# A change to a kernel

A Trainium2 kernel in raw Bass. Each change is traced through the code before it is run; then its result is given, and at the end why.

## The inputs

From the reference program:

~~~python
D_MODEL = 1024
BATCH = 1
SEQ = 512
DEPTH = 1
D_MIX = D_MODEL
ATTN_WIDTH = D_MIX // 2
SSM_WIDTH = D_MIX - ATTN_WIDTH
QK_NOPE_DIM = 128
QK_ROPE_DIM = 64
V_HEAD_DIM = 128
N_ATTN_HEADS = ATTN_WIDTH // V_HEAD_DIM
Q_RANK = D_MODEL // 4
KV_RANK = D_MODEL // 8
ROPE_THETA = 10000.0
Q_BLOCK = 128
SSM_GROUP_CH = 16
SSM_GROUPS = SSM_WIDTH // SSM_GROUP_CH
SSM_STATE = 64
DT_MIN = 1e-3
DT_MAX = 1e-1
EPS = 1e-6
SPLITS = (Q_RANK, KV_RANK, QK_ROPE_DIM, ATTN_WIDTH, SSM_WIDTH, SSM_WIDTH)
D_IN = sum(SPLITS)
DEPTH_2 = 2
HEAD_DIM = 64
N_NSA_HEADS = 8
N_NSA_KV = 2
NSA_GROUP = N_NSA_HEADS // N_NSA_KV
N_FOX_HEADS = 8
MIX_WIDTH = (N_NSA_HEADS + N_FOX_HEADS) * HEAD_DIM
N_BRANCH = 3
CMP_LEN = 32
CMP_STRIDE = 16
CMP_HIDDEN = 256
SEL_BLOCK = 64
SEL_TOPK = 16
WINDOW = 512
SEL_Q_BLOCK = 32
ROPE_THETA_2 = 500000.0
ROPE_DIMS = HEAD_DIM // 4
D_FF = 4 * D_MODEL
NORM_EPS = 1e-6
NEG_INF = -1e30
FORCED_SCORE = 1e4
NSA_Q_COLS = N_NSA_HEADS * HEAD_DIM
def setup_inputs(seed=0):
    out = dict(first_inputs(seed))
    for name, value in second_inputs(seed + 1).items():
        if name != "x":
            out[name + "_2"] = value
    return out
def setup_inputs(seed=0):
    import zlib
    import numpy as np
    out = dict(_drawn_inputs(seed))
    spreads = {}
    factors = {'s5_lam_re': 200.0,
     'b_glu': 8.0,
     'b_nsa_gate_2': 36.326,
     'cmp_pos_k_2': 8.0,
     'cmp_b1_k_2': 64.0,
     'cmp_b2_k_2': 200.0,
     'cmp_b1_v_2': 8.0,
     'cmp_b2_v_2': 6.528,
     's5_lam_im': 24.896,
     's5_log_dt': 26.168,
     's5_b_re': 34.376,
     's5_b_im': 34.432,
     's5_c_re': 34.008,
     's5_c_im': 34.472}
    for name, (base, spread) in spreads.items():
        noise = np.random.default_rng([zlib.crc32(name.encode()), seed]).standard_normal(out[name].shape)
        drawn = base * np.exp(spread * noise) if base else spread * noise
        out[name] = __import__('jax').numpy.asarray(drawn.astype(out[name].dtype))
    for name, factor in factors.items():
        out[name] = (out[name] * factor).astype(out[name].dtype)
    return out
~~~

## The kernel

This version passes the check below. Parts that the changes do not touch are left out, as marked.

~~~python
from contextlib import ExitStack
from collections import namedtuple
import numpy as np
import concourse.bass as bass
from concourse import mybir
F32 = mybir.dt.float32
F32R = mybir.dt.float32r
I32 = mybir.dt.int32
ALU = mybir.AluOpType
ACT = mybir.ActivationFunctionType
AX_X = mybir.AxisListType.X
P = 128
SEQ = 512
D = 1024
T = SEQ // P
KD = D // P
EPS = 1e-6
Q_RANK, KV_RANK, ROPE1 = 256, 128, 64
H1, NOPE, VD = 4, 128, 128
WIDE = 512
G, CH, ST = 32, 16, 64
L = 8
NC = SEQ // L
NQ, GQ = 4, 8
SCALE1 = float(NOPE + ROPE1) ** -0.5
# ... lines 26 to 39 left out
NS = 8
# ... lines 41 to 105 left out
    def __init__(self, name, slots, pieces, used, at=None):
        self.name, self.slots, self.at = name, slots, at
# ... lines 108 to 127 left out
DQ = 2 * GQ
NK = L + 1
def one_units(a, unit, colblock, quad, t_blocks, sem):
# ... lines 131 to 135 left out
    quad("ga", [((0, 512), t_blocks(w, (c_ga, c_ga + 512)))], sem.ga_ps, T)
# ... lines 137 to 141 left out
    unit("uq", 4, pieces, sem.latent_ps, 6)
    unit("ukv", 1, [(None, a["w_ukv"][0])], sem.latent_ps, 17)
# ... lines 144 to 146 left out
def build(nc, a, out, first=True, second=True):
# ... lines 148 to 160 left out
    with ExitStack() as ctx:
        sem = namedtuple("Semaphores", names)(*[ctx.enter_context(nc.semaphore("s_" + n)) for n in names])
# ... lines 163 to 166 left out
        psum = ctx.enter_context(nc.psum_tensor("ps", [P, 8, 512], F32))
        ps = [psum[:, b, :] for b in range(8)]
# ... lines 169 to 172 left out
        WR = sb("WR", NS, 1024)
        ident, swap2 = sb("ident", P), sb("swap2", P)
# ... lines 175 to 189 left out
        at_ff = nc.sbuf_base
# ... lines 191 to 194 left out
        at_BIG = nc.sbuf_base
        BIG = sb("BIG", BIGW)
        def parts(name, byte, *free):
            return nc.alloc_sbuf_tensor_at(name, [P, *free], F32R, offset=byte)
        HT_R, WR_R = parts("HT_R", at_HT, KD, SEQ), parts("WR_R", at_WR, NS, 1024)
# ... lines 200 to 214 left out
        U_ALL = [BIG[:, n:n + 1792] for n in (4096, 5888, 26368)]
        A21_ = carve(3584, 2, 256)
        uT_hi, uT_lo = parts("uT_hi", at_BIG, FG, SEQ), parts("uT_lo", at_BIG + 4 * 4096, FG, SEQ)
        Y = carve(8192, T, D)
# ... lines 219 to 256 left out
        def unit(name, slots, pieces, sema, value, at=None):
            units.append(Unit(name, slots, pieces, (sema, value), at))
        def colblock(name, w, c, n, sema, value, at=None):
            unit(name, 1, [((0, n), t_blocks(w, (c, c + n)))], sema, value, at)
# ... lines 261 to 264 left out
        B1 = int(first)
        if second:
            for l in range(DEPTH):
                w = a["w_in_2"][l]
                at = 0
# ... lines 270 to 316 left out
        by_name, at, owner, loads = {}, 0, [None] * NS, [0] * NS
# ... lines 318 to 333 left out
        def arrived(pe, name):
            u = by_name[name]
            pe.wait_ge(wring[u.slot], u.landed)
            return slots(u)
# ... lines 338 to 347 left out
        def parts_of(l, j):
# ... lines 349 to 354 left out
            parts = hi, WR_R[:, u.slot + i, :], WR[:, u.slot + i, :]
            if width is not None:
                parts = [WH_N1[:, j, :, :]] + [v.rearrange("p (k c) -> p k c", c=512)[:, :, 0:width] for v in parts[1:]]
            return u, *parts
        def split_hi(act, l, j):
# ... lines 360 to 367 left out
            nc.scalar.activation(hi, whole, ACT.Copy).then_inc(sem.w_hi, 1)
        def split_lo(eng, l, j):
            u, hi, lo, whole = parts_of(l, j)
            eng.wait_ge(sem.w_hi, NSPLIT * l + j + 1)
            nc.vector.tensor_tensor(lo, whole, hi.bitcast(F32), ALU.subtract).then_inc(sem.w_lo, 1)
# ... lines 373 to 380 left out
        def up_hi(act, l, f):
            u, hi, lo, whole = up_parts(l, f)
            act.wait_ge(wring[u.slot], u.landed)
            if f == 5:
                act.wait_ge(sem.post_y, 8 * (B1 + 2 * l + 1))
            elif f >= 6:
                act.wait_ge(sem.up_ps, NF * l + f - 1)
            nc.scalar.activation(hi, whole, ACT.Copy).then_inc(sem.w_hi, 1)
        def up_lo(dve, l, f):
            u, hi, lo, whole = up_parts(l, f)
            dve.wait_ge(sem.w_hi, NSPLIT * l + up_number(f) + 1)
            nc.vector.tensor_tensor(lo, whole, hi.bitcast(F32), ALU.subtract).then_inc(sem.w_lo, 1)
# ... lines 393 to 395 left out
        def down_hi(act, l, i):
# ... lines 397 to 402 left out
            nc.scalar.activation(hi, whole, ACT.Copy).then_inc(sem.w_hi, 1)
        def down_lo(dve, l, i):
            u, hi, lo, whole = down_parts(l, i)
            dve.wait_ge(sem.w_hi, NSPLIT * l + J_DOWN + i + 1)
            nc.vector.tensor_tensor(lo, whole, hi.bitcast(F32), ALU.subtract).then_inc(sem.w_lo, 1)
# ... lines 408 to 412 left out
        def step_hi(act, l, n):
# ... lines 414 to 417 left out
            nc.scalar.activation(H2[i][:], WR[:, u.slot, 512:1024], ACT.Copy).then_inc(sem.w_hi, 1)
            act.wait_ge(sem.t_sum, N_SUM * l + (n + 2 if n else 1))
            nc.scalar.activation(WH_MLP[2 * i + 1][:], T_ALL[i], ACT.Copy).then_inc(sem.w_hi, 1)
        def step_sums(dve, l, n):
# ... lines 422 to 427 left out
            nc.vector.tensor_tensor(t[:, 768:1024], b[:, 2, :], t[:, 512:768], ALU.subtract).then_inc(sem.t_sum, 1)
# ... lines 429 to 435 left out
        def step_lo_sums(dve, l, n):
            i = n % 2
            dve.wait_ge(sem.w_hi, NSPLIT * l + step_number(n) + 2)
            nc.vector.tensor_tensor(WH_MLP[2 * i][:], T_ALL[i], WH_MLP[2 * i + 1][:].bitcast(F32), ALU.subtract).then_inc(sem.w_lo, 1)
# ... lines 440 to 474 left out
        def norm_transpose(pe, v, t):
            pe.wait_ge(sem.xn, T * v + t + 1)
            for half in range(2):
                if v == 0 and t == 3 and half == 1:
                    pe.wait_ge(sem.cols_ready, 1)
# ... lines 480 to 508 left out
        def norm_hi(act, v, low, t):
            for i in (2 * t, 2 * t + 1):
                hi, _, whole = norm_parts(low, i)
                act.wait_ge(sem.x_gained, 8 * (v - 1) + i + 1)
                nc.scalar.activation(hi, whole, ACT.Copy).then_inc(sem.x_hi, 1)
        def norm_lo(pool, v, low, t):
            for i in (2 * t, 2 * t + 1):
                hi, lo, whole = norm_parts(low, i)
                pool.wait_ge(sem.x_hi, 8 * (v - 1) + i + 1)
                nc.gpsimd.tensor_tensor(lo, whole, hi.bitcast(F32), ALU.subtract).then_inc(sem.hT, 1)
# ... lines 519 to 622 left out
        def dve_link(ins, eng=nc.vector):
            chains["dve"] += 1
            ins.then_inc(sem.dve_chain, 1)
            eng.wait_ge(sem.dve_chain, chains["dve"])
# ... lines 627 to 634 left out
        if first:
            GA, GS = carve(0, T, WIDE), carve(2048, T, WIDE)
            ZT = carve(4096, 4, SEQ)
            YP = carve(6144, T, WIDE)
            ZN = postg[:].rearrange("p (a n) -> p a n", a=2)
            UT = carve(9216, G, NC)
            W1 = carve(11264, DQ, P)
            M3 = carve(13312, DQ, NK * CH)
            U8 = BIG[0:NC, 11264:11264 + G * P].rearrange("p (g n) -> p g n", g=G)
            M1 = carve(15616, DQ, L * CH)
            KT = BIG[0:CH, 11264:11264 + GQ * 240].rearrange("p (g n) -> p g n", g=GQ)
            TMP = BIG[:, 17664:17664 + 1152]
            TT = carve(18816, GQ, P)
            CC, SS_ = carve(19840, DQ, NC), carve(20864, DQ, NC)
            SA, SV = carve(21888, DQ, NC), carve(22912, DQ, NC + 1)
            B1_, B2_ = carve(23952, DQ, CH), carve(24208, DQ, CH)
            BB, BW = carve(24464, DQ, CH), carve(24720, DQ, CH)
            C1_, C2_ = carve(27904, 2, P), carve(25216, 2, P)
            CN = carve(25472, 4, P)
            AR, AI = carve(25984, NK, DG), carve(26560, NK, DG)
# ... lines 655 to 658 left out
            CRE_CRES, NCIM_CIM = BIG[:, 24976:25104], BIG[:, 28240:28368]
            DT_ = BIG[0:CH, 28368:28400]
            DK = BIG[0:CH, 28400:28528].rearrange("p (g n) -> p g n", g=GQ)
            DECAY = BIG[:, 28528:28592]
            CRE, CRES, NCIM, CIM = CRE_CRES[:, 0:DG], CRE_CRES[:, DG:], NCIM_CIM[:, 0:DG], NCIM_CIM[:, DG:]
            B12, BBW, CCSS = BIG[:, 23952:24464], BIG[:, 24464:24976], BIG[:, 19840:21888]
            W_LOW, W_HIGH = BIG[:, 4096:4864], BIG[:, 27136:27904]
            TN = nc.alloc_sbuf_tensor_at("TN", [P, DQ * NC], F32, offset=at_ff)[:].rearrange("p (g c) -> p g c", g=DQ)
            DEC = [BIG[:, 8192:8704], nc.alloc_sbuf_tensor_at("DEC1", [P, GQ * NC], F32, offset=at_ff + 4 * 1024)[:]]
# ... lines 668 to 674 stand in the diff
            QR, V1 = carve(12288, 2, SEQ), carve(13312, T, WIDE)
            COS1, SIN1 = BIG[:, 15360:15872], BIG[:, 15872:16384]
            O1 = carve(16384, T, WIDE)
            PR1, PT1 = carve(18432, 2, SEQ), carve(19456, 2, SEQ)
            YG, GT_ = carve(20480, T, WIDE), carve(22528, 4, SEQ)
            GTMP, BGLU = carve(24576, 2, WIDE), BIG[:, 25600:26112]
            ANG, ROT = carve(26112, 2, SEQ), carve(27136, 2, SEQ)
            POS = BIG[:, 8704:8704 + 512].bitcast(I32)
            JUNK1 = BIG[:, 28160:28672]
            MIX1_LO = parts("MIX1_LO", at_BIG, KD, SEQ)
            WO_HI = [parts(f"WO_HI{i}", at_BIG + 4 * at, 1024)
                     for i, at in enumerate((12288, 15360, 5120, 24576, 6144, 7168, 13312, 14336))]
            WO_ORDER = ((0, 2), (0, 3), (1, 2), (1, 3), (0, 0), (0, 1), (1, 0), (1, 1))
            KRT = ZT[:, 3, :]
            JUNK_Z = hidr[:].rearrange("p a b c d -> p (a b c d)")[:, 0:256]
            col = sb("col", 8)
            rows1 = sb("rows1", P, parts=R_NORM)
            swap1 = sb("swap1", P)
            ass, ams, ars = sb("ass", 2, T), sb("ams", T), sb("ars", 2, T)
        def one_params_dma(queue):
# ... lines 695 to 701 left out
            queue.dma_start(DROW, a["s5_d"][0].rearrange("(g h) -> g h", h=CH)).then_inc(sem.par_in, 16)
        def one_bc_dma(act, q):
# ... lines 704 to 707 left out
            for d in range(2):
                re, im = (a[n][0, d, gs_].rearrange("g p h -> p g h") for n in ("s5_b_re", "s5_b_im"))
                for dst, parts in ((B1_, (re, im)), (B2_, (im, re))):
                    for o in range(2):
                        act.dma_start(dst[ST * o:ST * o + ST, GQ * d:GQ * d + GQ, :], parts[o]).then_inc(sem.bc_in, 16)
                re, im = (a[n][0, d, gs_].rearrange("g h p -> (g h) p") for n in ("s5_c_re", "s5_c_im"))
                for order, parts in enumerate(((re, im), (im, re))):
                    for o in range(2):
                        act.dma_start(CN[:, 2 * order + d, ST * o:ST * o + ST], parts[o]).then_inc(sem.bc_in, 16)
        N_BC, N_PAR = 16 * 2 * 8, 16 * 8
        BANK_GS, BANK_ZA, BANK_GA = (6, 7, 2, 3), (6, 7, 2, 3), (6, 7, 2, 6)
        def one_pe(pe):
# ... lines 720 to 723 left out
            for i in range(2):
                nc.tensor.transpose(ps[6][:, DG * i:DG * i + DG], LAM[:, i, :], ident[0:DG, 0:DG])
            nc.tensor.transpose(ps[6][0:CH, P:P + G], DROW, ident[0:G, 0:G]).then_inc(sem.par_ps, 1)
# ... lines 727 to 746 left out
            def ga(m, k_from=0, k_to=KD):
                if k_from == 0:
                    pe.wait_ge(*((sem.znT, 1), (sem.znT, 2), (sem.znT, 3), (sem.ga, 1))[m])
                natural("ga", BANK_GA[m], m, 512, sem.ga_ps, k_from, k_to)
# ... lines 751 to 755 left out
            for b in range(4):
                for g in range(8):
                    last = nc.tensor.transpose(ps[b][:, NC * g:NC * g + NC], U8[:, 8 * b + g, :], ident[0:NC, 0:NC])
# ... lines 759 to 794 left out
            ga(0, 0, 2)
            s5_pe_taps(pe, 2)
            ga(0, 2, 8)
            zT(3)
            ga(1)
            ga(2, 0, 4)
            s5_pe_outputs(pe, 2)
            s5_pe_c(pe, 3)
            s5_pe_front(pe, 3, 0)
            ga(2, 4, 6)
            s5_pe_front(pe, 3, 1)
            ga(2, 6, 8)
            s5_pe_states(pe, 3)
# ... lines 808 to 813 stand in the diff
            attention_pe(pe)
            mix_pe(pe)
        def s5_pe_c(pe, q):
            pe.wait_ge(sem.bc_in, N_BC * (q + 1))
            if q:
                pe.wait_ge(sem.tap_sb, q)
            for j in range(4):
                last = nc.tensor.transpose(ps[4][:, P * j:P * j + P], CN[:, j, :], ident[:])
            last.then_inc(sem.cT_ps, 1)
        def s5_pe_front(pe, q, d):
            pe.wait_ge(sem.m1, 2 * q + d + 1)
            if q:
                pe.wait_ge(sem.turned, 4 * q)
            for b in (2 * d, 2 * d + 1):
                if d:
                    pe.wait_ge(sem.w1T, 4 * q + b - 1)
                for j in range(4):
                    last = nc.tensor.transpose(ps[b % 2][:, P * j:P * j + P], M1[:, 4 * b + j, :], ident[:])
                last.then_inc(sem.m1T_ps, 1)
        def s5_pe_states(pe, q):
            for d in range(2):
                pe.wait_ge(sem.w1T, 4 * q + 3 + d)
                for g in range(GQ):
                    u = UT[:, GQ * q + g, :]
                    last = nc.tensor.matmul(ps[d][:, NC * g:NC * g + NC], W1[:, GQ * d + g, :], u[:, ::-1] if d else u,
                                            start=True, stop=True)
                last.then_inc(sem.st_ps, 1)
        def s5_pe_taps(pe, q):
# ... lines 842 to 844 left out
            for b in range(2):
                for part in range(3):
                    for j in range(4):
                        g = 4 * b + j
                        rows = slice(32 * j, 32 * j + CH)
                        lo, hi = ps[4][rows, 240 * b:240 * b + P], ps[4][rows, 240 * b + P:240 * b + 240]
                        if part == 0:
                            last = nc.tensor.matmul(lo, BB[:, GQ + g, :], M3[:, GQ + g, CH:NK * CH], start=True, stop=True)
                        elif part == 1:
                            last = nc.tensor.matmul(lo[:, P - CH:P], BB[:, g, :], M3[:, g, 0:CH], start=False, stop=True,
                                                    skip_group_check=True)
                        else:
# ... lines 857 to 886 stand in the diff
                pe.wait_ge(sem.geT, m + 1)
                if m == 0:
                    pe.wait_ge(sem.rq, 2)
                    pe.wait_ge(sem.rope_done, 3)
                for k in range(4):
# ... lines 892 to 919 stand in the diff
                else:
                    pe.wait_ge(sem.rq, r)
                nc.tensor.matmul(ps[ROPE_BANK[r]][:], swap1[:], KRT if r == 0 else QR[:, r - 1, :], start=True, stop=True)\
                    .then_inc(sem.latent_ps, 1)
# ... lines 924 to 930 stand in the diff
        def attention_pe(pe):
            pe.wait_ge(sem.geT, T)
            pe.wait_ge(sem.v1, T)
            pe.wait_ge(sem.score_lo, 2 * H1 + 1 + H1)
            for u in range(NU1 + 4):
                if u < NU1:
                    h, m = u // T, u % T
                    if u >= 3:
                        pe.wait_ge(sem.a_exp, u - 2)
                    tok = slice(P * m, P * m + P)
                    product(ps[u % 3][:], [QN_R[:, h, tok], QN_LO[:, h, tok]], [KN_R[:, h, :], KN_LO[h]], True, False)
# ... lines 942 to 946 left out
                if 0 <= w < NU1:
# ... lines 948 to 952 left out
                    for b in range(T):
                        last = nc.tensor.transpose(ps[3 + w % 2][:, P * b:P * b + P], PR1[:, w % 2, P * b:P * b + P], ident[:])
                    last.then_inc(sem.a_pT_ps, 1)
                if u in SSM_TURN:
# ... lines 957 to 960 left out
                    for k in range(4):
                        last = nc.tensor.transpose(ps[7][:, P * k:P * k + P], YG[:, m, P * k:P * k + P], ident[:])
                    last.then_inc(sem.m1ix_ps, 1)
                w = u - 3
                if 0 <= w < NU1:
# ... lines 966 to 969 left out
                    for b in range(T):
                        last = nc.tensor.matmul(ps[5 + h % 2][:, P * m:P * m + P], PT1[:, w % 2, P * b:P * b + P],
                                                V1[:, b, P * h:P * h + P], start=(b == 0), stop=(b == T - 1))
# ... lines 973 to 978 left out
        def wo_hi(act, i):
            hi, lo, whole, u = wo_parts(i)
            act.wait_ge(wring[u.slot], u.landed)
            nc.scalar.activation(hi, whole, ACT.Copy).then_inc(sem.mix1_act, 1)
        def wo_lo(pool, i):
            hi, lo, whole, u = wo_parts(i)
            pool.wait_ge(sem.mix1_act, WO_HI_COUNT[i])
            nc.gpsimd.tensor_tensor(lo, whole, hi.bitcast(F32), ALU.subtract).then_inc(sem.wo_lo, 1)
        def mix1_parts(v, m, k0):
            return v[:, k0:k0 + 4, :].rearrange("p k (c i) -> p k i c", i=L)[:, :, 2 * m:2 * m + 2, :]
        def mix1_hi(act, i, bank, row, k0):
            act.wait_ge(sem.m1ix_ps, i + 1)
            dst = mix1_parts(HT_R, i % T, k0)
            for k in range(4):
                last = nc.scalar.activation(dst[:, k, :, :], ps[bank][:, P * k:P * k + P].rearrange("p (i c) -> p i c", i=2), ACT.Copy,
                                            scale=cols[:, row + k:row + k + 1])
            last.then_inc(sem.mix1_act, 1)
        def mix_pe(pe):
# ... lines 997 to 1007 left out
            pe.wait_ge(sem.a_o, H1 - 1)
# ... lines 1009 to 1025 left out
        TT2 = nc.vector.tensor_tensor
# ... lines 1027 to 1055 left out
        def one_params(dve):
            (LR, LI, TH, ER, SN, CS_, DEN, T1, T2), UC, US, EA = one_params_names()
            dve.wait_ge(sem.trig, NK + 2)
# ... lines 1059 to 1094 left out
        def one_phases(dve):
# ... lines 1096 to 1118 left out
            nc.vector.memset(DEC[1][:, 0::NC], 0.0).then_inc(sem.par, 1)
# ... lines 1120 to 1184 left out
        def s5_scans(dve, q):
# ... lines 1186 to 1191 left out
            TT2(flat(TN), flat(SA), flat(TN), ALU.add).then_inc(sem.turned, 2)
            dve.wait_ge(sem.turned, 4 * q + 2)
# ... lines 1194 to 1196 left out
        def s5_main(dve, q):
            of = lambda v, d: v[:, GQ * d:GQ * d + GQ, :]
            states = lambda d: SV[:, GQ * d:GQ * d + GQ, 1 - d:NC + 1 - d]
# ... lines 1200 to 1207 left out
            for d in range(2):
                TT2(rotated(d), rotated(d), of(TN, d), ALU.subtract).then_inc(sem.turned, 1)
            dve.wait_ge(sem.turned, 4 * q + 4)
        def one_dve(dve):
# ... lines 1212 to 1223 left out
            nc.vector.memset(SV[:, 0:GQ, 0:1], 0.0)
            nc.vector.memset(SV[:, GQ:DQ, NC:NC + 1], 0.0)
            s5_taps_basis(dve, 0)
            s5_phases(dve, 0)
            copy_cols(dve)
            for q in range(NQ):
                s5_scans(dve, q)
                if q + 1 < NQ:
                    s5_b_bar(dve, q + 1)
                s5_main(dve, q)
                if q + 1 < NQ:
                    s5_weights(dve, q + 1)
                    s5_taps_basis(dve, q + 1)
# ... lines 1237 to 1255 stand in the diff
                    TT2(KR_HL[:, 1, :], KRT, KR_HL[:, 0, :].bitcast(F32), ALU.subtract).then_inc(sem.score_lo, 1)
                    return
                for i in range(2):
                    h, half, other = 2 * r - 2 + i, slice(64 * i, 64 * i + 64), slice(64 - 64 * i, 128 - 64 * i)
                    dve.wait_ge(sem.score_hi, 2 * H1 + 2 + h)
                    TT2(QS[other, h, :], QR[half, r - 1, :], QS[half, h, :].bitcast(F32), ALU.subtract).then_inc(sem.score_lo, 1)
            for r in range(3):
                raw = KRT if r == 0 else QR[:, r - 1, :]
                b = ROPE_BANK[r]
                dve.wait_ge(sem.latent_ps, 2 * H1 + 2 + r + 1)
# ... lines 1266 to 1278 stand in the diff
                dve.wait_ge(sem.glu_ps, m + 1)
                if m >= 2:
                    dve.wait_ge(sem.glu_y, m - 1)
                TT2(GTMP[:, m % 2, :], ps[4 + m][:], BGLU, ALU.add).then_inc(sem.glu_x, 1)
                if m >= 1:
                    glu_gate(dve, m - 1)
            glu_gate(dve, T - 1)
            for u in range(NU1 + 4):
                if u < NU1:
# ... lines 1288 to 1297 left out
                if 4 <= u < 4 + T:
                    m = u - 4
                    dve.wait_ge(sem.mixer_rstd, m + 1)
                    nc.vector.scalar_tensor_tensor(YG[:, m, :], YG[:, m, :], ars[:, 0, m:m + 1], GS[:, m, :], ALU.mult, ALU.mult)\
# ... lines 1302 to 1305 left out
                if z >= 0 and z % 4 == 3:
# ... lines 1307 to 1311 left out
                    for m in range(T):
                        last = TS(O1[:, m, P * h:P * h + P], ps[5 + h % 2][:, P * m:P * m + P], r[:, m:m + 1], None, ALU.mult)
                        if m == T - 1 or h == H1 - 1:
# ... lines 1315 to 1322 left out
        def mix1_copy(dve, i, bank, row, k0):
            dve.wait_ge(sem.at_o if k0 == 0 else sem.ssm_o, T)
            dve.wait_ge(sem.mix1_act, MIX1_HI_COUNT[i])
            hi, lo = mix1_parts(HT_R, i % T, k0), mix1_parts(MIX1_LO, i % T, k0)
            for k in range(4):
                last = nc.vector.scalar_tensor_tensor(lo[:, k, :, :], ps[bank][:, P * k:P * k + P].rearrange("p (i c) -> p i c", i=2),
                                                      cols[:, row + k:row + k + 1], hi[:, k, :, :].bitcast(F32), ALU.mult, ALU.subtract)
            last.then_inc(sem.m1ix, 1)
        def glu_gate(dve, m):
            dve.wait_ge(sem.glu_s, m + 1)
            TT2(YG[:, m, :], YG[:, m, :], GTMP[:, m % 2, :], ALU.mult).then_inc(sem.glu_y, 1)
        def one_act(act, post_gain):
# ... lines 1335 to 1342 left out
            for k in range(NK):
                nc.scalar.activation(EA[:, k, :], ER, ACT.Exp, scale=float(k)).then_inc(sem.trig, 1)
            nc.scalar.activation(DT_, ps[6][0:CH, P:P + G], ACT.Copy).then_inc(sem.dt_e, 1)
# ... lines 1346 to 1357 left out
            def phases_head(q):
                act.wait_ge(sem.par, 2)
                if q:
                    act.wait_ge(sem.turned, 4 * q)
                mine = lambda v: four(v)[:, :, GQ * q:GQ * q + GQ, :]
                nc.scalar.activation(four(CC)[:, :, :, 0:8], mine(C8), ACT.Copy)
                nc.scalar.activation(four(SS_)[:, :, :, 0:8], mine(S8), ACT.Copy).then_inc(sem.tables, 1)
# ... lines 1365 to 1373 left out
            def turned_c(q):
# ... lines 1375 to 1378 left out
                nc.scalar.activation(C2_.rearrange("p a n -> p (a n)"), ps[4][:, 256:512], ACT.Copy, scale=-1.0).then_inc(sem.cT, 1)
            def weights_turned(q, d):
                for b in (2 * d, 2 * d + 1):
                    act.wait_ge(sem.m1T_ps, 4 * q + b + 1)
                    if q and b == 0:
                        act.wait_ge(sem.st_ps, 2 * q)
                        act.wait_ge(sem.toep, 128 * q)
                    nc.scalar.activation(W1[:, 4 * b:4 * b + 4, :], ps[b % 2][:].rearrange("p (g n) -> p g n", g=4), ACT.Copy)\
                        .then_inc(sem.w1T, 1)
            def states_turned(q):
                for d in range(2):
                    act.wait_ge(sem.st_ps, 2 * q + d + 1)
                    if q:
                        act.wait_ge(sem.turned, 4 * q)
                    src = ps[d][:].rearrange("p (g c) -> p g c", g=GQ)
                    nc.scalar.activation(TN[0:ST, GQ * d:GQ * d + GQ, :], src[ST:P], ACT.Copy)
                    nc.scalar.activation(TN[ST:P, GQ * d:GQ * d + GQ, :], src[0:ST], ACT.Copy, scale=-1.0).then_inc(sem.turn_sb, 1)
            def sums_turned(q, d):
# ... lines 1397 to 1399 left out
                nc.scalar.activation(TN[ST:P, GQ * d:GQ * d + GQ, :], src[0:ST], ACT.Copy, scale=-1.0).then_inc(sem.turn_sb, 1)
            def taps_out(q):
# ... lines 1402 to 1405 left out
                last.then_inc(sem.tap_sb, 1)
            def toeplitz(q):
# ... lines 1408 to 1410 left out
                for i in range(L):
                    c = CH * (L - 1 - i)
                    act.dma_start(TT[CH * i:CH * i + CH, :, :], KT[:, :, c:c + P]).then_inc(sem.toep, 16)
            def outputs(q):
# ... lines 1415 to 1421 left out
                last.then_inc(sem.yp, 1)
# ... lines 1423 to 1425 left out
            def ga(m):
                act.wait_ge(sem.ga_ps, m + 1)
                nc.scalar.activation(GA[:, m, :], ps[BANK_GA[m]][:], ACT.Silu).then_inc(sem.ga, 1)
            def za(m):
# ... lines 1430 to 1442 left out
                nc.scalar.activation(z[:, 256:384], src[:, 256:384], ACT.Copy, scale=zrs[:, m, 1:2]).then_inc(sem.zn, 1)
            def zT(m):
                act.wait_ge(sem.znT_ps, m + 1)
                src = ps[BANK_ZA[m]]
                for k in range(4):
                    last = nc.scalar.activation(ZT[:, k, P * m:P * m + P], src[:, P * k:P * k + P], ACT.Copy,
                                                scale=cols[:, R_QN + k:R_QN + k + 1] if k < 3 else 1.0)
                last.then_inc(sem.znT, 1)
            turned_c(0)
            for b in range(4):
                act.wait_ge(sem.uT_ps, b + 1)
                nc.scalar.activation(UT[:, 8 * b:8 * b + 8, :], ps[b][:].rearrange("p (g c) -> p g c", g=8), ACT.Copy).then_inc(sem.uT, 1)
# ... lines 1455 to 1496 left out
            ga(0)
            phases_head(3)
            outputs(2)
            ga(1)
# ... lines 1501 to 1504 left out
            decays(3)
            ga(2)
            taps_out(3)
            toeplitz(3)
            sums_turned(3, 0)
            sums_turned(3, 1)
            ga(3)
            outputs(3)
# ... lines 1513 to 1545 stand in the diff
            for u in range(NU1):
                act.wait_ge(sem.a_min, u + 1)
                if u >= 2:
                    act.wait_ge(sem.a_pT_ps, u - 1)
                nc.scalar.activation(PR1[:, u % 2, :], ps[u % 3][:], ACT.Exp, bias=mn[:, u % 4:u % 4 + 1], scale=-1.0,
                                     accum_out=rs[:, u:u + 1]).then_inc(sem.a_exp, 1)
                if 1 <= u <= T:
                    m = u - 1
                    act.wait_ge(sem.glu_y, m + 1)
                    if m:
                        act.wait_ge(sem.mixer_sq, m)
                    nc.scalar.activation(JUNK1, YG[:, m, :], ACT.Square, accum_out=ass[:, 0, m:m + 1]).then_inc(sem.mixer_sq, 1)
# ... lines 1558 to 1564 left out
            for m in range(T):
                act.wait_ge(sem.a_o, H1 + m)
# ... lines 1567 to 1577 left out
        def one_pool(pool):
# ... lines 1579 to 1585 left out
            def taps(q):
                pool.wait_ge(sem.dt_e, 2)
                pool.wait_ge(sem.tap_sb, q + 1)
                pool_link(nc.gpsimd.tensor_tensor(DK, ident[0:CH, None, 0:CH].to_broadcast([CH, GQ, CH]),
                                                  DT_[:, GQ * q:GQ * q + GQ, None].to_broadcast([CH, GQ, CH]), ALU.mult))
                nc.gpsimd.tensor_tensor(KT[:, :, P - CH:P], KT[:, :, P - CH:P], DK, ALU.add).then_inc(sem.taps, 1)
# ... lines 1592 to 1932 left out
        def two_act(act, l, post_gain):
# ... lines 1934 to 1939 left out
            def evacuate(n):
# ... lines 1941 to 1956 left out
                else:
                    dst, scale = (fq, -SCALE2) if n < 20 else (fk, 1.0)
# ... lines 1959 to 1980 left out
            nc.scalar.activation(gx[:], gx[:], ACT.Exp, scale=-1.0).then_inc(sem.gate_e, 1)
# ... lines 1982 to 1986 left out
            nc.scalar.activation(ffm[:], ffm[:], ACT.Exp, scale=-1.0).then_inc(sem.ff_part, 1)
# ... lines 1988 to 2015 left out
            def mix_hi(k):
# ... lines 2017 to 2019 left out
                copy(HT_R[:, k, :], HL_MIX[0][:, k, :]).then_inc(sem.mixT_hi, 1)
            for u in range(NU2 + 4):
# ... lines 2022 to 2024 left out
                for o in range(2):
                    if u < NU2:
# ... lines 2027 to 2032 left out
                        nc.scalar.activation(PR[u % 4][:, o, 0:w], s_bank(u, o)[:, 0:w], ACT.Exp, bias=mn[:, i:i + 1],
                                             scale=-1.0, accum_out=rs[:, 2 * u + o:2 * u + o + 1]).then_inc(sem.s_exp, 1)
# ... lines 2035 to 2073 left out
            def pair_hi(p):
                act.wait_ge(sem.u_act, N_ACT * l + 5 * p + 3)
                nc.scalar.activation(U_HI[p % 3][:, 0:768], U_ALL[p % 3][:, 0:768], ACT.Copy).then_inc(sem.u_act, 1)
            def pair_hi_sums(p):
                pair_summed(act, p)
                nc.scalar.activation(U_HI[p % 3][:, 768:1792], U_ALL[p % 3][:, 768:1792], ACT.Copy).then_inc(sem.u_act, 1)
# ... lines 2080 to 2144 left out
        def two_dve(dve, l):
# ... lines 2146 to 2294 left out
            def first_pair_sums():
                part = lambda i: U_ALL[0][:, 256 * i:256 * i + 256]
# ... lines 2297 to 2300 left out
                nc.vector.tensor_tensor(part(S4), part(A12), part(S2), ALU.subtract).then_inc(sem.t_sum, 1)
# ... lines 2302 to 2376 left out
        def add_outputs(dve, l, half, tiles):
            for t in tiles:
                dve.wait_ge(sem.down, down_count(l, half, t if half else 3))
                bank, y = ps[in_bank(t, half)][:], Y[:, t, 512 * half:512 * half + 512]
                nc.vector.tensor_tensor(bank, bank, y, ALU.add).then_inc(sem.mlp_sum, 1)
        def two_pool(pool, l):
# ... lines 2383 to 2427 left out
            for p in range(NPAIR):
                if p:
                    part = lambda i: U_ALL[p % 3][:, 256 * i:256 * i + 256]
# ... lines 2431 to 2434 left out
                    nc.gpsimd.tensor_tensor(part(S4), part(A12), part(S2), ALU.subtract).then_inc(sem.u_pool, 1)
                    pool.wait_ge(sem.u_pool, N_POOL * l + 3 * p)
                for n, cols_ in enumerate((slice(0, 768), slice(768, 1792))):
# ... lines 2438 to 2440 left out
                    nc.gpsimd.tensor_tensor(U_LO[p % 3][:, cols_], U_ALL[p % 3][:, cols_], U_HI[p % 3][:, cols_].bitcast(F32),
                                            ALU.subtract).then_inc(sem.u_pool, 1)
            for f in range(F_PLAIN, NF):
# ... lines 2444 to 2448 left out
                nc.gpsimd.tensor_tensor(uT_lo[:, i, :], r, uT_hi[:, i, :].bitcast(F32), ALU.subtract).then_inc(sem.u_pool, 1)
# ... lines 2450 to 2495 left out
        def turn_rows(pe):
            pe.wait_ge(sem.rows_in, N_ROWS)
            nc.tensor.transpose(ps[5][:, 0:ROWS], rows[:], ident[:]).then_inc(sem.cols_ps, 1)
        def copy_cols(dve):
            dve.wait_ge(sem.cols_ps, B1 + 1)
            nc.vector.tensor_copy(cols[:, R_NORM:ROWS], ps[5][:, R_NORM:ROWS]).then_inc(sem.cols_ready, 1)
            dve.wait_ge(sem.cols_ready, B1 + 1)
# ... lines 2503 to 2528 left out
        def _(sp):
# ... lines 2530 to 2533 left out
            for u in units:
                if u.name == "za":
                    one_bc_dma(sp, 0)
                    load_small(sp)
                    sp.dma_start(POS, a["positions"].to_broadcast([P, SEQ])).then_inc(sem.small_in, 16)
# ... lines 2539 to 2543 left out
                if u.name == "glu":
                    sp.wait_ge(sem.small_in, N_EARLY)
                    sp.wait_ge(sem.turned, 4 * NQ)
# ... lines 2547 to 2571 left out
        def _(pool):
# ... lines 2573 to 2581 left out
            if second:
                pool.wait_ge(sem.cols_ready, B1 + 1)
# ... lines 2584 to 2587 left out
        def _(act):
            act.dma_start(ident[:], a["c_ident"]).then_inc(sem.consts_in, 16)
# ... lines 2590 to 2596 left out
            if second:
                act.wait_ge(sem.cols_ready, B1 + 1)
# ... lines 2599 to 2606 left out
        def _(pe):
            pe.wait_ge(sem.consts_in, 16)
            pe.wait_ge(sem.const_set, 6)
            if first:
                pe.wait_ge(sem.rows_in, N_ROWS1)
                nc.tensor.transpose(ps[7][:, 0:R_NORM], rows1[:], ident[0:R_NORM, 0:R_NORM]).then_inc(sem.cols_ps, 1)
# ... lines 2613 to 2621 left out
        def _(dve):
            dve.wait_ge(sem.const_set, 6)
            if first:
                dve.wait_ge(sem.cols_ps, 1)
                nc.vector.tensor_copy(cols[:, 0:R_NORM], ps[7][:, 0:R_NORM]).then_inc(sem.cols_ready, 1)
                dve.wait_ge(sem.cols_ready, 1)
# ... lines 2628 to 2658 left out
~~~

## The check

Each version is built for the chip and then run in the instruction-level simulator with its race detector on. The run must end, and the outputs must be finite and agree with the reference within bounds. A version can fail by a data race, a semaphore race, a deadlock, NaN or inf, wrong values, a read of memory that it has not written, or a refusal by the build. The simulator fills memory that was never written with NaN and refuses most reads of bytes that still belong to an earlier tile.

## Change 1, to the kernel above

~~~diff
--- before.py
+++ after.py
@@ -668,7 +668,7 @@
             C8, S8 = (v.rearrange("p (g n) -> p g n", n=L) for v in (cos2, sin2))
             zss, zms, zrs = BIG[:, 28592:28594], BIG[:, 28594:28596], BIG[:, 28596:28604].rearrange("p (t n) -> p t n", n=2)
             QN_R, KN_R = parts("QN_R", at_BIG + 4 * 8192, H1, SEQ), parts("KN_R", at_BIG + 4 * 10240, H1, SEQ)
-            QN_LO, KN_LO01, KN_LO23 = HT_R[:, 0:H1, :], parts("KN_LO01", at_BIG + 4 * 4096, 2, SEQ), parts("KN_LO23", at_BIG + 4 * 7168, 2, SEQ)
+            QN_LO, KN_LO01, KN_LO23 = HT_R[:, 0:H1, :], parts("KN_LO01", at_BIG + 4 * 4096, 2, SEQ), parts("KN_LO23", at_ff, 2, SEQ)
             KN_LO = KN_LO01[:, 0, :], KN_LO01[:, 1, :], KN_LO23[:, 0, :], KN_LO23[:, 1, :]
             QS = parts("QS", at_BIG + 4 * 26112, H1, SEQ)
             KR_HL = parts("KR_HL", at_BIG + 4 * 6144, 2, SEQ)
@@ -808,6 +808,7 @@
             ga(3, 0, 2)
             s5_pe_taps(pe, 3)
             ga(3, 2, 8)
+            query_pe(pe)
             s5_pe_outputs(pe, 3)
             latent_pe(pe)
             glu_pe(pe)
@@ -857,30 +858,29 @@
                             last = nc.tensor.matmul(hi, BB[:, g, :], M3[:, g, CH:L * CH], start=True, stop=True)
             last.then_inc(sem.tap_ps, 1)
         def s5_pe_outputs(pe, q):
-            pe.wait_ge(sem.toep, 128 * (q + 1))
-            pe.wait_ge(sem.turned, 4 * (q + 1))
             if q:
                 pe.wait_ge(sem.yp, q)
-            for j in range(GQ // 2):
-                for part in range(3):
-                    for i in range(2):
-                        g = 2 * j + i
-                        y = ps[5][NC * i:NC * i + NC, P * j:P * j + P]
-                        if part == 0:
-                            last = nc.tensor.matmul(y, UT[:, GQ * q + g, :], TT[:, g, :], start=True, stop=True)
-                        elif part == 1:
-                            last = nc.tensor.matmul(y, SV[:, g, 0:NC], M3[:, g, CH:NK * CH], start=False, stop=True,
-                                                    skip_group_check=True)
-                        else:
-                            last = nc.tensor.matmul(y, SV[:, GQ + g, 1:NC + 1], M3[:, GQ + g, 0:L * CH], start=False, stop=True,
-                                                    skip_group_check=True)
+            else:
+                pe.wait_ge(sem.cols_ready, B1 + 1)
+            for part in range(3):
+                pe.wait_ge(*((sem.toep, 128 * (q + 1)), (sem.turned, 4 * q + 3), (sem.turned, 4 * q + 4))[part])
+                for g in range(GQ):
+                    y = ps[5][NC * (g % 2):NC * (g % 2) + NC, P * (g // 2):P * (g // 2) + P]
+                    if part == 0:
+                        last = nc.tensor.matmul(y, UT[:, GQ * q + g, :], TT[:, g, :], start=(g < 2), stop=True, skip_group_check=True)
+                    elif part == 1:
+                        last = nc.tensor.matmul(y, SV[:, g, 0:NC], M3[:, g, CH:NK * CH], start=False, stop=True,
+                                                skip_group_check=True)
+                    else:
+                        last = nc.tensor.matmul(y, SV[:, GQ + g, 1:NC + 1], M3[:, GQ + g, 0:L * CH], start=False, stop=True,
+                                                skip_group_check=True)
             last.then_inc(sem.y_ps, 1)
         def glu_pe(pe):
             pe.wait_ge(sem.ge, 1)
             for m in range(T):
                 pe.wait_ge(sem.v1, m + 1)
                 for k in range(4):
-                    last = nc.tensor.transpose(ps[m][:, P * k:P * k + P], YG[:, m, P * k:P * k + P], ident[:])
+                    last = nc.tensor.transpose(ps[HEAD_BANK[m]][:, P * k:P * k + P], YG[:, m, P * k:P * k + P], ident[:])
                 last.then_inc(sem.geT_ps, 1)
             wv = block_of("glu", pe, 512)
             for m in range(T):
@@ -892,28 +892,31 @@
                     last = nc.tensor.matmul(ps[4 + m][:], GT_[:, k, P * m:P * m + P], wv[:, k, :], start=(k == 0), stop=(k == 3))
                 last.then_inc(sem.glu_ps, 1)
         ROPE_BANK = (6, 7, 4)
+        HEAD_BANK = (2, 3, 0, 1)
+        Q_DONE, QR_DONE = (1, 2, 4, 5), (3, 6)
+        def query(pe, bank, at):
+            wq = arrived(pe, "uq")
+            for k in range(2):
+                c = 768 * k + at
+                last = nc.tensor.matmul(ps[bank][:], wq[:, c:c + P], ZT[:, k, :], start=(k == 0), stop=(k == 1))
+            last.then_inc(sem.latent_ps, 1)
+        def query_pe(pe):
+            pe.wait_ge(sem.znT, T)
+            pe.wait_ge(sem.ga, 3)
+            query(pe, HEAD_BANK[0], 0)
+            query(pe, HEAD_BANK[1], P)
+            pe.wait_ge(sem.tap_sb, NQ)
+            query(pe, 4, 512)
+            pe.wait_ge(sem.turned, 4 * NQ - 2)
+            query(pe, HEAD_BANK[2], 2 * P)
+            query(pe, HEAD_BANK[3], 3 * P)
         def latent_pe(pe):
-            wq = arrived(pe, "uq")
-            pe.wait_ge(sem.turned, 4 * NQ)
-            pe.wait_ge(sem.znT, T)
-            for h in range(H1):
-                if h == 2:
-                    pe.wait_ge(sem.ga, 3)
-                for k in range(2):
-                    last = nc.tensor.matmul(ps[h][:], wq[:, 768 * k + P * h:768 * k + P * h + P], ZT[:, k, :],
-                                            start=(k == 0), stop=(k == 1))
-                last.then_inc(sem.latent_ps, 1)
-            for r in range(2):
-                if r == 1:
-                    pe.wait_ge(sem.yp, NQ)
-                for k in range(2):
-                    c = 768 * k + 512 + P * r
-                    last = nc.tensor.matmul(ps[4 + r][:], wq[:, c:c + P], ZT[:, k, :], start=(k == 0), stop=(k == 1))
-                last.then_inc(sem.latent_ps, 1)
+            pe.wait_ge(sem.yp, NQ)
+            query(pe, 5, 512 + P)
             wk = arrived(pe, "ukv")
             for h in range(H1):
                 pe.wait_ge(sem.score_lo, h + 1)
-                nc.tensor.matmul(ps[h][:], wk[:, 256 * h:256 * h + P], ZT[:, 2, :], start=True, stop=True).then_inc(sem.latent_ps, 1)
+                nc.tensor.matmul(ps[HEAD_BANK[h]][:], wk[:, 256 * h:256 * h + P], ZT[:, 2, :], start=True, stop=True).then_inc(sem.latent_ps, 1)
             for r in range(3):
                 if r == 0:
                     pe.wait_ge(sem.ga, T)
@@ -924,7 +927,7 @@
             wvv = wk.rearrange("p (h c) -> p h c", h=H1)[:, :, NOPE:NOPE + VD]
             for m in range(T):
                 pe.wait_ge(sem.score_lo, H1 + m + 1)
-                nc.tensor.matmul(ps[m][:], ZT[:, 2, P * m:P * m + P], wvv, start=True, stop=True).then_inc(sem.latent_ps, 1)
+                nc.tensor.matmul(ps[HEAD_BANK[m]][:], ZT[:, 2, P * m:P * m + P], wvv, start=True, stop=True).then_inc(sem.latent_ps, 1)
         NU1 = H1 * T
         SSM_TURN, SSM_HI, SSM_LO = (6, 9, 12, 15), (7, 10, 13), (8, 11, 14, 17)
         AT_BANK = (2, 3, 7, 6)
@@ -1237,19 +1240,21 @@
                     s5_phases(dve, q + 1)
             dve.wait_ge(sem.small_in, N_EARLY)
             ang = ANG[:, 0, :]
-            dve_link(nc.vector.tensor_copy(ANG[:, 1, :].rearrange("p (i c) -> p i c", i=L), POS.rearrange("p (c i) -> p i c", i=L)))
+            nc.vector.tensor_copy(ANG[:, 1, :].rearrange("p (i c) -> p i c", i=L), POS.rearrange("p (c i) -> p i c", i=L))\
+                .then_inc(sem.angle, 1)
+            dve.wait_ge(sem.angle, 1)
             dve_link(TS(ang, ANG[:, 1, :], col[:, 0:1], None, ALU.mult))
             reduce_angle(ang, ROT[:, 0, :], ROT[:, 1, :]).then_inc(sem.angle, 1)
             for h in range(H1):
                 dve.wait_ge(sem.score_hi, h + 1)
-                nc.vector.scalar_tensor_tensor(QN_LO[:, h, :], ps[h][:], -SCALE1, QN_R[:, h, :].bitcast(F32), ALU.mult, ALU.subtract)\
+                nc.vector.scalar_tensor_tensor(QN_LO[:, h, :], ps[HEAD_BANK[h]][:], -SCALE1, QN_R[:, h, :].bitcast(F32), ALU.mult, ALU.subtract)\
                     .then_inc(sem.score_lo, 1)
+            for h in range(H1):
+                dve.wait_ge(sem.score_hi, H1 + h + 1)
+                TT2(KN_LO[h], ps[HEAD_BANK[h]][:], KN_R[:, h, :].bitcast(F32), ALU.subtract).then_inc(sem.score_lo, 1)
             dve.wait_ge(sem.trig, NK + 4)
             TS(SIN1, SIN1, col[:, 1:2], None, ALU.mult).then_inc(sem.angle, 1)
-            dve.wait_ge(sem.angle, 2)
-            for h in range(H1):
-                dve.wait_ge(sem.score_hi, H1 + h + 1)
-                TT2(KN_LO[h], ps[h][:], KN_R[:, h, :].bitcast(F32), ALU.subtract).then_inc(sem.score_lo, 1)
+            dve.wait_ge(sem.angle, 3)
             def rope_lo(r):
                 if r == 0:
                     dve.wait_ge(sem.score_hi, 2 * H1 + 1)
@@ -1266,13 +1271,11 @@
                 TT2(ROT[:, r % 2, :], raw, COS1, ALU.mult)
                 dve_link(TT2(ps[b][:], ps[b][:], SIN1, ALU.mult))
                 TT2(raw, ROT[:, r % 2, :], ps[b][:], ALU.add).then_inc(sem.rope_done, 1)
-                if r == 2:
-                    rope_lo(0)
-                    rope_lo(1)
-            rope_lo(2)
             for m in range(T):
                 dve.wait_ge(sem.geT_ps, m + 1)
-                nc.vector.tensor_copy(GT_[:, :, P * m:P * m + P], ps[m][:].rearrange("p (k n) -> p k n", k=4)).then_inc(sem.geT, 1)
+                nc.vector.tensor_copy(GT_[:, :, P * m:P * m + P], ps[HEAD_BANK[m]][:].rearrange("p (k n) -> p k n", k=4)).then_inc(sem.geT, 1)
+            for r in range(3):
+                rope_lo(r)
             for m in range(T):
                 if m == 0:
                     dve.wait_ge(sem.bglu_in, 16)
@@ -1513,33 +1516,34 @@
             act.wait_ge(sem.turned, 4 * NQ)
             act.dma_start(BGLU, a["b_glu"].to_broadcast([P, WIDE])).then_inc(sem.bglu_in, 16)
             act.wait_ge(sem.angle, 1)
+            for h in range(H1):
+                act.wait_ge(sem.latent_ps, Q_DONE[h])
+                nc.scalar.activation(QN_R[:, h, :], ps[HEAD_BANK[h]][:], ACT.Copy, scale=-SCALE1).then_inc(sem.score_hi, 1)
+            for r in range(2):
+                act.wait_ge(sem.latent_ps, QR_DONE[r])
+                nc.scalar.activation(QR[:, r, :], ps[4 + r][:], ACT.Copy, scale=-SCALE1).then_inc(sem.rq, 1)
+            for h in range(H1):
+                act.wait_ge(sem.latent_ps, H1 + 2 + h + 1)
+                nc.scalar.activation(KN_R[:, h, :], ps[HEAD_BANK[h]][:], ACT.Copy).then_inc(sem.score_hi, 1)
+            act.wait_ge(sem.angle, 2)
             nc.scalar.activation(SIN1, ROT[:, 0, :], ACT.Sin).then_inc(sem.trig, 1)
             nc.scalar.activation(COS1, ROT[:, 1, :], ACT.Sin).then_inc(sem.trig, 1)
             act.wait_ge(sem.yp, NQ)
             nc.scalar.activation(YG, YP, ACT.Gelu_apprx_tanh).then_inc(sem.ge, 1)
-            for h in range(H1):
-                act.wait_ge(sem.latent_ps, h + 1)
-                nc.scalar.activation(QN_R[:, h, :], ps[h][:], ACT.Copy, scale=-SCALE1).then_inc(sem.score_hi, 1)
-            for r in range(2):
-                act.wait_ge(sem.latent_ps, H1 + r + 1)
-                nc.scalar.activation(QR[:, r, :], ps[4 + r][:], ACT.Copy, scale=-SCALE1).then_inc(sem.rq, 1)
-            for h in range(H1):
-                act.wait_ge(sem.latent_ps, H1 + 2 + h + 1)
-                nc.scalar.activation(KN_R[:, h, :], ps[h][:], ACT.Copy).then_inc(sem.score_hi, 1)
             def rope_hi(r):
                 act.wait_ge(sem.rope_done, r + 1)
                 if r == 0:
+                    act.wait_ge(sem.ge, 1)
                     nc.scalar.activation(KR_HL[:, 0, :], KRT, ACT.Copy).then_inc(sem.score_hi, 1)
                     return
                 for i in range(2):
                     half = slice(64 * i, 64 * i + 64)
                     nc.scalar.activation(QS[half, 2 * r - 2 + i, :], QR[half, r - 1, :], ACT.Copy).then_inc(sem.score_hi, 1)
-            rope_hi(0)
-            rope_hi(1)
             for m in range(T):
                 act.wait_ge(sem.latent_ps, 2 * H1 + 5 + m + 1)
-                nc.scalar.activation(V1[:, m, :], ps[m][:], ACT.Copy).then_inc(sem.v1, 1)
-            rope_hi(2)
+                nc.scalar.activation(V1[:, m, :], ps[HEAD_BANK[m]][:], ACT.Copy).then_inc(sem.v1, 1)
+            for r in range(3):
+                rope_hi(r)
             for m in range(T):
                 act.wait_ge(sem.glu_x, m + 1)
                 nc.scalar.activation(GTMP[:, m % 2, :], GTMP[:, m % 2, :], ACT.Sigmoid).then_inc(sem.glu_s, 1)
~~~

### Trace

1. The diff, hunk by hunk.
 - `KN_LO23` moves from BIG word 7168 to `at_ff`.
 - `query_pe(pe)` is inserted before `s5_pe_outputs(pe, 3)`.
 - `s5_pe_outputs`: three passes over eight groups in bank 5, `start=(g < 2)`, staged waits on toep and turned, a cols_ready wait at q=0.
 - `glu_pe` and the latent matmuls use `HEAD_BANK = (2, 3, 0, 1)`.
 - `query`/`query_pe` take five of the six query matmuls out of `latent_pe`; latent_ps order changes.
 - DVE: the POS copy increments angle; KN_LO precedes the SIN1 scaling; geT copies precede all `rope_lo`.
 - ACT: QN, QR and KN copies precede Sin and Gelu; V1 precedes all `rope_hi`; a ge wait is added.

2. `s5_pe_outputs` and the written bits. Does one `start` per half suffice? Group 0 writes partitions 0–63, columns 0–127; group 1 writes partitions 64–127. The Trainium skill's PSUM page says a first matmul clears bits for the whole 2 KiB bank on the quadrants it writes. So g=0 clears quadrants 0 and 1, g=1 clears 2 and 3. Groups 2 to 7 of part 0 run with `start=False` onto columns 128–511, find clear bits and overwrite. Group 2 is on the same quadrants as group 0 but other columns, so its bits stay separate. Parts 1 and 2 find set bits and add. No later start clears a partial sum. Values stand.

3. Staged waits. `s5_scans` adds 2 to turned, reaching 4q+2; `s5_main` adds 1 for each d. At q=3: 14, 15, 16. Part 1 reads `SV[:, g, 0:NC]`, the d=0 half, at 15; column 0 comes from the early memset. Part 2 reads the d=1 half at 16. The increment sits on the final subtract of each half, assuming `rotated(d)`, whose definition is left out, is the states view. Part 0 needs only UT and TT, guarded by toep 128(q+1), eight DMAs of 16. y_ps still rides the last matmul of part 2.

4. Bank 5 at q=0. The turned wait used to cover `copy_cols` reading `ps[5]`; now `cols_ready >= B1 + 1` = 2 does, and `copy_cols` increments to that value. It precedes `s5_scans(dve, 0)` on DVE, so the old turned wait already required it and no new cycle arises. For q≥1 yp covers ACT's read.

5. `query_pe` banks. Bank 2 last held `ga(2)` (BANK_GA[2]=2): ga ≥ 3 means it was evacuated. Bank 3 held z tile 3: znT ≥ 4 covers its read, and ZT is then complete. Bank 4 held taps: tap_sb ≥ 4 is `taps_out(3)`. Banks 0 and 1 held states: read by `states_turned(3)` and presumably by `s5_scans`, whose body is partly left out; the increment to 14 is on the add of SA and TN, results built from those reads. Closed as far as the printed lines show.

6. Can the early block deadlock? PE stands before outputs(3) waiting on znT, ga 3, tap_sb 4, turned 14. ACT order is ga(2), taps_out(3), toeplitz(3), sums_turned, ga(3), outputs(3); ga(2) and taps_out(3) need only PE work already issued (`ga(2, 6, 8)`, `s5_pe_taps(pe, 3)`). DVE's scans need states(3), also issued. The weights "uq" take four ring slots, those of the za quad, which frees at za_ps = T, reached by `za(3, 5, 8)` earlier on PE. The printed SP wait at "glu" is turned 16, which needs no outputs(3). No cycle.

7. latent_ps counts. Order now: head 0→1, head 1→2, QR0→3, head 2→4, head 3→5, QR1→6. `Q_DONE = (1, 2, 4, 5)` and `QR_DONE = (3, 6)` match. uq's release at 6 still follows its last reader. Keys are 7–10, ropes 11–13, values 14–17; ACT's V1 waits 2·4+5+m+1 = 14..17, and ukv frees at 17. QR1 goes to bank 5 after yp 4, so outputs(3) has been read.

8. Reuse of head banks. Key h overwrites its bank after score_lo h+1, the DVE read, itself after ACT's score_hi. Value m waits score_lo 5+m, now issued by the KN_LO loop placed earlier. Transposes wait v1 m+1. Attention waits geT 4, covering banks 0–3.

9. BIG overlaps of the earlier ACT copies. QN_R covers 8192–10240: DEC[0], POS (8704–9216) and half of UT. ACT has passed outputs(3), thus PE's y_ps 4, and turned 16; POS is covered by `act.wait_ge(sem.angle, 1)`, now on the DVE copy that reads it. KN_R and QR cover UT, W1 and KT; PE's part 0 waited toep 512, so toeplitz DMAs are done. QN_LO overwrites HT_R after score_hi, which follows y_ps 4 and so ga(3)'s matmuls.

10. KN_LO before Gelu. KN_LO01 at 4096–5120 is ZT planes 0 and 1. Are queries still reading them? KN_LO[0] follows score_hi 5, which follows latent_ps 7, after query 6. KN_LO23 at its old place would overwrite YP before Gelu reads it; at `at_ff` it takes 2·512·4 = 4096 bytes, exactly TN (16·64·4), below DEC1. TN's last reader is DVE's final subtract, followed by DVE's wait for turned 16. ACT's writes to TN are ordered through turn_sb. Which second-layer tensor lies at `at_ff` is left out; nothing printed writes it during attention.

11. KR_HL at 6144–7168 also lies in YP. `rope_hi(0)` runs on ACT after Gelu and waits ge 1; the low half follows score_hi 9. Ordered.

12. angle counts: copy 1, reduction 2, SIN1 3. ACT waits 1 then 2; DVE waits 1 then 3. Sin reads ROT after 2, and DVE's rope loop overwrites ROT only after trig NK+4, still ahead of that loop. Other users of angle would be in left-out lines.

13. Reordered tails. QS (26112–28160) covers ANG and ROT; rope_hi(2) needs rope_done 3, and rope_hi(1) writes only the ANG half. score_hi runs 4+4+1+4 and rope_lo waits 9, then 10+h; score_lo ends at 13 = 2·4+1+4, the attention wait. DVE's geT needs PE transposes, which need v1 and ge from ACT, both issued before rope_hi; rope_hi needs rope_done, which DVE emits before geT. V1 needs latent 14..17: PE reaches these with rq 2, ga 4 and score_lo 8, all earlier in their queues. glu's wait on rope_done 3 precedes nothing those engines lack. No cycle.

14. Weighing. The riskiest access is KN_LO written before Gelu has read YP; the move of KN_LO23 onto TN, dead after turned 16, closes it. Next is the single-start accumulation, closed by the bank-wide, per-quadrant clearing. What remains is unseen users of `at_ff`, angle, and banks 0 and 1. The forecast is that the version passes.

Verdict before the run: it passes the check (chance of passing: 82 in 100).

### Result

The version passed the check. It also gave the right result on a Trainium2 chip.

## Why change 1 passed

A near version failed with a data race:

~~~text
PsumBankConflict: PSUM bank conflict (core 0): PE WRITE(ps) and the earlier DVE READ(ps) both use PSUM bank 5, partitions 0-31, and nothing orders them: the earlier instruction is DVE instruction #128 and engine PE is only synchronized with DVE instructions through #118.
Prior Instruction I-15125 : DVE TensorCopy wait:S[s_cols_ps]>=2 out=[dt.float32@cols_set+19:[[128, 128], [1, 109]]] in=[dt.float32@ps_set+2579:[[4096, 128], [1, 109]]]  update:S[s_cols_ready]++1
[cut]
~~~

From that version to this one:

~~~diff
--- before.py
+++ after.py
@@ -669,5 +669,5 @@
             zss, zms, zrs = BIG[:, 28592:28594], BIG[:, 28594:28596], BIG[:, 28596:28604].rearrange("p (t n) -> p t n", n=2)
             QN_R, KN_R = parts("QN_R", at_BIG + 4 * 8192, H1, SEQ), parts("KN_R", at_BIG + 4 * 10240, H1, SEQ)
-            QN_LO, KN_LO01, KN_LO23 = HT_R[:, 0:H1, :], parts("KN_LO01", at_BIG + 4 * 4096, 2, SEQ), parts("KN_LO23", at_BIG + 4 * 7168, 2, SEQ)
+            QN_LO, KN_LO01, KN_LO23 = HT_R[:, 0:H1, :], parts("KN_LO01", at_BIG + 4 * 4096, 2, SEQ), parts("KN_LO23", at_ff, 2, SEQ)
             KN_LO = KN_LO01[:, 0, :], KN_LO01[:, 1, :], KN_LO23[:, 0, :], KN_LO23[:, 1, :]
             QS = parts("QS", at_BIG + 4 * 26112, H1, SEQ)
@@ -861,4 +861,6 @@
             if q:
                 pe.wait_ge(sem.yp, q)
+            else:
+                pe.wait_ge(sem.cols_ready, B1 + 1)
             for part in range(3):
                 pe.wait_ge(*((sem.toep, 128 * (q + 1)), (sem.turned, 4 * q + 3), (sem.turned, 4 * q + 4))[part])
@@ -866,5 +868,5 @@
                     y = ps[5][NC * (g % 2):NC * (g % 2) + NC, P * (g // 2):P * (g // 2) + P]
                     if part == 0:
-                        last = nc.tensor.matmul(y, UT[:, GQ * q + g, :], TT[:, g, :], start=True, stop=True)
+                        last = nc.tensor.matmul(y, UT[:, GQ * q + g, :], TT[:, g, :], start=(g < 2), stop=True, skip_group_check=True)
                     elif part == 1:
                         last = nc.tensor.matmul(y, SV[:, g, 0:NC], M3[:, g, CH:NK * CH], start=False, stop=True,
@@ -1532,4 +1534,5 @@
                 act.wait_ge(sem.rope_done, r + 1)
                 if r == 0:
+                    act.wait_ge(sem.ge, 1)
                     nc.scalar.activation(KR_HL[:, 0, :], KRT, ACT.Copy).then_inc(sem.score_hi, 1)
                     return
~~~

The place that could most easily have broken is PSUM bank 5 on the first trip. `copy_cols` reads `ps[5][:, R_NORM:ROWS]` on DVE. The passing kernel began `s5_pe_outputs` with `pe.wait_ge(sem.turned, 4 * (q + 1))`. DVE raises `turned` only in `s5_scans` and `s5_main`, both issued after `copy_cols` and its wait on `cols_ready`, so that read was over before PE wrote.

The change splits this wait by part. Part 0 at q = 0 waits only for `toep` 128, which follows taps and DMAs and not this DVE copy. The new `pe.wait_ge(sem.cols_ready, B1 + 1)`, value 2, restores the order.

The near version lacks that line. Its message names the pair: the DVE TensorCopy, `wait:S[s_cols_ps]>=2`, reading from element 2579 = 5·512 + 19, 109 columns, against a PE write to bank 5, partitions 0-31, with PE synchronized to DVE only through #118 while the copy is #128.

The deciding rule is in the message and in the Trainium skill's PSUM page: two engines on one bank and quadrant must be ordered, whatever the columns. The near version was not run on a chip.

The trace in hindsight. Step 4 decided it: it saw that the old `turned` wait covered `copy_cols` and that `cols_ready` at 2 now does, and the near version's message confirms exactly this pair.

Step 14 ranked the KN_LO write first and left the bank 5 wait out of its summary, although step 4 had closed it.

Steps 3, 5, 10 and 12 leaned on left-out lines: the definition of `rotated`, part of `s5_scans`, other users of `at_ff`, and other users of `angle`. The pass, in the simulator and on the chip, shows no fault from them in those runs.

To carry over. When one wait is split so that the first matmuls start earlier, list every other engine's access to that PSUM bank which the old wait happened to order, and find the line that now orders each one.
